# A change to a kernel

A Trainium2 kernel in Tile. Each change is traced through the code before it is run; then its result is given, and at the end why.

## The inputs

From the reference program:

~~~python
D_MODEL = 1024
BATCH = 1
SEQ = 256
DEPTH = 1
LRU_WIDTH = 512
LRU_BLOCKS = 8
LRU_BD = LRU_WIDTH // LRU_BLOCKS
LRU_C = 8.0
CONV_W = 4
DIFF_HEADS = 4
DIFF_HD = 64
DIFF_QBLK = 128
SWA_HEADS = 8
SWA_KV_HEADS = 2
SWA_GROUP = SWA_HEADS // SWA_KV_HEADS
SWA_HD = 64
WINDOW = 128
SWA_BLK = WINDOW
N_BRANCHES = 3
BRANCH_WIDTH = 512
REL_BUCKETS = 32
REL_MAX_DIST = 128
N_ATTN_HEADS = DIFF_HEADS + SWA_HEADS
N_EXPERTS = 32
TOP_K = 4
D_FF = 1024
SWIGLU_LIMIT = 7.0
SWIGLU_ALPHA = 1.702
MOE_BLK = 128
NORM_EPS = 1e-6
NEG_INF = -1e30
IN_SPLITS = (LRU_WIDTH, LRU_WIDTH,
             DIFF_HEADS * 2 * DIFF_HD, DIFF_HEADS * 2 * DIFF_HD, DIFF_HEADS * 2 * DIFF_HD,
             SWA_HEADS * SWA_HD, SWA_KV_HEADS * SWA_HD, SWA_KV_HEADS * SWA_HD,
             N_BRANCHES * D_MODEL)
IN_WIDTH = sum(IN_SPLITS)
MEM_LEN = 256
SSM_WIDTH = 512
SSM_GROUP = 16
SSM_GROUPS = SSM_WIDTH // SSM_GROUP
SSM_STATE = 64
DSA_HEADS = 8
DSA_HEAD_DIM = 64
IDX_HEADS = 4
IDX_DIM = 64
def setup_inputs(seed=0):
    out = dict(first_inputs(seed))
    for name, value in second_inputs(seed + 1).items():
        if name != "x":
            out[name + "_2"] = value
    return out
def setup_inputs(seed=0):
    import zlib
    import numpy as np
    out = dict(_drawn_inputs(seed))
    spreads = {}
    factors = {'norm_mix': 3.009,
     'lru_ba': 8.0,
     'lru_bx': 8.0,
     'diff_qnorm': 3.5,
     'diff_knorm': 8.0,
     'diff_subln': 3.221,
     'swa_qnorm': 6.079,
     'swa_knorm': 4.982,
     'swa_sinks': 5.72,
     'b1': 4.225,
     'b2': 5.015,
     'g_mem_2': 8.0,
     'lam_re_2': 200.0,
     'c_re_2': 175.616,
     'g_q_2': 30.292,
     'g_k_2': 28.281,
     'g_qm_2': 8.0,
     'g_km_2': 8.0,
     'b_expert_2': 34.092,
     'lam_im_2': 64.0,
     'log_dt_2': 64.0,
     'b_re_2': 64.0,
     'b_im_2': 64.0,
     'c_im_2': 64.0,
     'w_glu_2': 4.536,
     'g_ffn_2': 6.79,
     'b_group_2': 8.0}
    for name, (base, spread) in spreads.items():
        noise = np.random.default_rng([zlib.crc32(name.encode()), seed]).standard_normal(out[name].shape)
        drawn = base * np.exp(spread * noise) if base else spread * noise
        out[name] = jnp.asarray(drawn.astype(out[name].dtype))
    for name, factor in factors.items():
        out[name] = (out[name] * factor).astype(out[name].dtype)
    return out
~~~

## The kernel

This version passes the check below. Parts that the changes do not touch are left out, as marked.

~~~python
import math
from contextlib import ExitStack
import numpy as np
import concourse.bass as bass
import concourse.tile as tile
from concourse import mybir
from concourse._compat import with_exitstack
F32 = mybir.dt.float32
F32R = mybir.dt.float32r
BF = mybir.dt.bfloat16
I32 = mybir.dt.int32
AF = mybir.ActivationFunctionType
# ... lines 13 to 28 left out
GROUPS1 = [[(0, 0, 64), (1, 0, 32), (2, 0, 32)], *([(i, 0, 64), (i, 64, 32), (i + 1, 0, 32)] for i in range(3, 13, 2)),
           *([(i, 0, 64), (i + 1, 0, 32), (i + 2, 0, 32)] for i in range(13, 31, 3)), [(31, 0, 32)]]
def shape_constants():
# ... lines 32 to 51 left out
    return {k: np.asarray(v, np.float32) for k, v in parts.items()}, hot.reshape(33, 766).astype(np.float32)
# ... lines 53 to 59 left out
def lay_out(g):
    consts, hot = shape_constants()
    first = {"c": as_columns(g["c"]), "norm_mix": as_columns(g["norm_mix"]), "b_ada": as_columns(g["b_ada"]),
             **{n: v for n, v in consts.items() if n != "anti"}}
# ... lines 64 to 79 left out
    key = 31 - e + 100000 * (e == 0)
    rank, places = [None] * 32, [None] * 32
    order = {96: iter(range(1, 6)), 64: iter([0, *range(6, 12)]), 32: iter(range(12, 32))}
    for group in GROUPS1:
        for i, s0, m in group:
            places[i] = s0 + m
    for i, n in enumerate(places):
        rank[i] = next(order[n])
    route["key_row"], route["rank"], route["places"] = on_all(np.float32(key)), on_all(np.float32(rank)), on_all(np.float32(places))
    route["key_col"] = np.tile(np.float32(key).reshape(32, 1), (4, 1))
# ... lines 90 to 110 left out
def packed(g):
    packs, hot = lay_out(g)
    arrays = {n: np.concatenate(list(p.values()), 1) for n, p in packs.items()}
    spans = {}
    for n, p in packs.items():
        o = 0
        for k, v in p.items():
# ... lines 118 to 128 left out
def two_block_kernel(ctx: ExitStack, tc: tile.TileContext, A, spans, out, stop=None, dbg=None, only=None):
# ... lines 130 to 137 left out
    NRING = 2
    ring = ctx.enter_context(tc.tile_pool(name="ring", bufs=NRING))
    const = ctx.enter_context(tc.tile_pool(name="const", bufs=1))
    res = ctx.enter_context(tc.tile_pool(name="res", bufs=1))
    dram = ctx.enter_context(tc.tile_pool(name="dram", bufs=1, space=DRAM))
    rings = [[ring, NRING, 0, "ring"]]
    def chunk(parts):
        i = next((i for i, r in enumerate(rings) if r[2] < r[1]), None)
        if i is None:
            for r in rings:
                r[2] = 0
            i = 0
        rings[i][2] += 1
        w = rings[i][0].tile([128, 4096], F32, tag="w", name="w")
        for view, src in parts(w):
            nc.sync.dma_start(view, src)
        return w
    opened = {}
    def open_ring(name, n, side):
# ... lines 157 to 165 stand in the diff
    def load_cols(mat, c0, n):
        kt = mat.shape[0] // 128
        return chunk(lambda w: [(w[:, 0:kt * n].rearrange("p (k f) -> p k f", k=kt),
                                 mat[:, c0:c0 + n].rearrange("(k p) f -> p k f", p=128))])[:, 0:kt * n].rearrange("p (k f) -> p k f", k=kt)
    def column_blocks(mat, c0, n):
        w = load_cols(mat, c0, n)
        return [w[:, k, :] for k in range(w.shape[1])]
    def row_blocks(parts):
        w = chunk(lambda w: parts(w.rearrange("p (k f) -> p k f", k=4))).rearrange("p (k f) -> p k f", k=4)
        return [w[:, k, 512 * dc:512 * dc + 512] for dc in range(2) for k in range(4)]
    packs = {}
    def load_pack(pool, name, eng):
        packs[name] = pool.tile(list(A[name].shape), F32, name=name)
        eng.dma_start(packs[name], A[name])
    def C(name, k=0, n=1):
# ... lines 181 to 189 left out
    def rsqrt(pool, y, ms, scale, tag):
# ... lines 191 to 195 left out
        for _ in range(3):
# ... lines 197 to 199 left out
    def expm1_small(pool, q, s, x, tag):
        shape = list(x.shape)
# ... lines 202 to 214 left out
    def exp_small(pool, y, x, tag):
        q = pool.tile(list(x.shape), F32, tag=tag + "q", name=tag + "q")
        s = pool.tile(list(x.shape), F32, tag=tag + "s", name=tag + "s")
# ... lines 218 to 225 left out
    class Weights:
        def __init__(self, pool, depth, specs):
            self.pool, self.depth, self.ready, self.after = pool, depth, [], None
            self.blocks = self.all_blocks(specs)
        def fill(self):
            while len(self.ready) < self.depth:
                self.more((V, G)[len(self.ready) % 2])
# ... lines 233 to 235 left out
        def more(self, eng=V):
            w = next(self.blocks, None)
            if w is None:
                if self.after and len(self.after.ready) < self.after.depth:
# ... lines 240 to 243 left out
            self.ready.append((hi, lo))
        def product(self, ps, lhs, nk, done):
            hi, lo = lhs
            p = {}
            for h in range(0, nk, 4):
                for t in range(2):
                    for kk in range(4):
                        whi, wlo = self.ready[0 if t else kk]
# ... lines 252 to 257 left out
                        if t:
                            self.ready.pop(0)
# ... lines 260 to 263 left out
    class Lanes:
        def __init__(self, n):
            self.lanes, self.left = [[] for _ in range(n + 1)], {}
# ... lines 267 to 272 left out
        def step(self, lane, entry):
# ... lines 274 to 276 left out
            r = next(entry[1], self)
            if r is self:
# ... lines 279 to 282 left out
        def advance(self):
            for entry in list(self.lanes[-1]):
# ... lines 285 to 288 left out
        def until(self, *names):
            while any(self.left.get(n) for n in names):
                yield
        def run(self, main):
            for _ in main:
# ... lines 294 to 326 left out
    def mixer1(cx):
        ps = cx.enter_context(tc.tile_pool(name="psA", bufs=2, space=PSUM))
        tail = cx.enter_context(tc.tile_pool(name="tailA", bufs=1))
# ... lines 330 to 335 left out
        pa = main.enter_context(tc.tile_pool(name="pa1", bufs=1, side="right"))
# ... lines 337 to 356 left out
        with tc.tile_pool(name="t0", bufs=1, side="right") as t0:
# ... lines 358 to 396 left out
            for k in range(8):
                hk = t0.tile([128, 256], F32, tag="hk", name="hk", bufs=4)
                V.tensor_scalar(hk, xT[:, k, :], s1[:, k:k + 1], mc[:, k:k + 1], op0=OP.mult, op1=OP.add)
                act(hT[0][:, k, :], xT[:, k, :], AF.Identity, scale=s1[:, k:k + 1], bias=mc[:, k:k + 1])
# ... lines 401 to 403 left out
        pa = main.enter_context(tc.tile_pool(name="pa2", bufs=1, side="right"))
        sm = main.enter_context(tc.tile_pool(name="smA", bufs=2, side="right"))
# ... lines 406 to 452 left out
        lanes.add(2, "bias", bias_stream())
# ... lines 454 to 465 left out
        hb = pa.tile([128, 8], F32)
        def small_stream():
# ... lines 468 to 492 left out
            V.tensor_scalar(hb[:, 0:4], CW("lru_ba"), 0.5, None, op0=OP.mult)
            V.tensor_scalar(hb[:, 4:8], CW("lru_bx"), 0.5, None, op0=OP.mult)
# ... lines 495 to 511 left out
        ready = {}
# ... lines 513 to 545 left out
        def diff_stream(hp, b):
            yield from lanes.until("dq", "dk", "small")
            W = 128 * (b + 1)
            sc = [ps.tile([128, 2, 256], F32, tag="sc", name="sc") for _ in range(2)]
# ... lines 550 to 559 left out
            for m in range(2):
                for a in range(2):
                    act(s_[:, m, a, :W], s_[:, m, a, :W], AF.Exp, bias=mx[:, m, a:a + 1], accum_out=l[:, m, a:a + 1])
# ... lines 563 to 573 left out
            aT = sm.tile([128, 2, 2, 128], F32, tag="aT", name="aT", bufs=4)
            act(aT[:, :, :b + 1, :], pt[:, :, :b + 1, :], AF.Copy)
            yield 2
            po = ps.tile([128, 2, 128], F32, tag="o", name="po")
            for a in range(2):
                for kt in range(b + 1):
                    PE.matmul(po[:, a, :], aT[:, a, kt, :], dv[:, kt, 128 * (2 * hp + a):128 * (2 * hp + a) + 128],
                              start=(kt == 0), stop=(kt == b))
            on = sm.tile([128, 256], F32, tag="on", name="on")
# ... lines 583 to 589 left out
        def swa_stream(gp, b):
            yield from lanes.until("sq", "skv")
            W = 128 * (b + 1)
            sc = [ps.tile([128, 2, 256], F32, tag="sc", name="sc") for _ in range(2)]
# ... lines 594 to 610 left out
            for kv in range(2):
                for a in range(2):
                    act(s_[:, kv, a, :W], s_[:, kv, a, :W], AF.Exp, bias=mx[:, kv, a:a + 1], accum_out=l[:, kv, a:a + 1])
# ... lines 614 to 621 left out
            for a in range(2):
# ... lines 623 to 626 left out
                aT = sm.tile([128, 2, 2, 128], F32, tag="aT", name="aT", bufs=4)
                act(aT[:, :, :b + 1, :], pt[:, :, :b + 1, :], AF.Copy)
                aTs.append(aT)
# ... lines 630 to 638 left out
        def lru_stream():
# ... lines 640 to 650 left out
            for i in range(4):
# ... lines 652 to 654 left out
                act(ta[:, i, :], p[:, 0, :], AF.Tanh, scale=0.5, bias=hb[:, i:i + 1])
                act(ti[:, i, :], p[:, 1, :], AF.Tanh, scale=0.5, bias=hb[:, 4 + i:5 + i])
                act(ta[:, i, :], ta[:, i, :], AF.Tanh, scale=sp[:, i:i + 1], bias=sp[:, i:i + 1])
# ... lines 658 to 687 left out
        def main1():
            first = True
            for what, *at in PLAN1:
                if what == "gate":
                    yield from gate(*at)
                elif what == "up":
                    n, = at
                    yield from lanes.until(("lru", "diff", "swa")[n])
                    if n == 0:
                        pair("lru", 0)
                        for t in range(2):
                            split(*(x[:, :, 128 * t:128 * t + 128] for x in o["lru"]), ti[:, :, 128 * t:128 * t + 128])
                        yield from lanes.until("ada")
                        V.tensor_tensor(mc[:, 24:48], mc[:, 24:48], CW("b_ada")[:, 24:48], OP.add)
                        main.close()
# ... lines 703 to 708 stand in the diff
                            if n == 0 and dc and not i:
                                turn_merged(range(2))
                            yield
                    first = False
                else:
                    name, = at
                    yield from W.product(pj, hT, 8, lambda t, p: on_tm(name, t, p))
                    if name == "dv":
                        for hp in range(2):
                            lanes.add(hp, "diff", *(diff_stream(hp, b) for b in (1, 0)))
                    elif name == "skv":
                        for gp in range(2):
                            lanes.add(gp, "swa", *(swa_stream(gp, b) for b in (1, 0)))
                    elif name == "gr":
                        lanes.add(2, "lru", lru_stream())
# ... lines 724 to 730 left out
        for dc in range(2):
            def done(t, p):
# ... lines 733 to 735 left out
                E1["r"].piece(t, dc)
            for i, _ in enumerate(W.product(pj, hT, 8, done)):
                if (dc, i) == (0, 1):
                    E1["r"] = start_route1(ps)
                    b1_steps = split_b1()
                if (0, 1) <= (dc, i) <= (1, 0):
                    next(b1_steps)
                elif (dc, i) == (1, 1):
                    for _ in b1_steps:
                        pass
                    E1["r"].turn(0)
                elif (dc, i) == (1, 2):
                    E1["r"].product(0)
        if stop == "x1":
            dump(xres)
            return True
        E1["r"].turn(1)
        E1["r"].product(1)
        finish_route1(ps, E1["r"])
        if stop == "route":
# ... lines 756 to 761 stand in the diff
        m8 = pool.tile([128, 2, 8], F32, name=tag + "m8")
        rp = pool.tile([128, 2, n + 8 - ntop], F32, name=tag + "rp")
        sel = pool.tile([128, 2, n], F32, name=tag + "sel")
        V.memset(lg[:, :, n:], SENT)
        for t in range(2):
            V.max(m8[:, t, :], lg[:, t, :])
        V.memset(m8[:, :, ntop:], SENT)
        for t in range(2):
            V.match_replace(rp[:, t, :], m8[:, t, :], lg[:, t, :], GONE)
        V.tensor_scalar(sel, rp[:, :, 0:n], GONE, None, op0=OP.is_equal)
        return sel, m8
    class Route:
        def __init__(self, ps, pm, pr, w, n, gcol, grow, xT):
            self.ps, self.pm, self.pr, self.n, self.grow = ps, pm, pr, n, grow
            self.xT = xT
# ... lines 777 to 781 left out
            self.tri = pm.tile([128, 128], BF, name="tri")
            V.tensor_copy(self.tri, CW("strict"))
# ... lines 784 to 826 left out
                        for eng, sl in ((V, slice(0, 640)), (G, slice(640, 1024))):
                            eng.tensor_tensor(self.u[:, t, sl], self.u[:, t, sl], b[:, t, sl], OP.subtract)
                    yield
        def places(self, sel, tag, meanwhile):
            selb = self.selb = self.pr.tile([128, 2, 32], BF, name=tag + "selb")
            V.tensor_copy(selb, sel)
            p = self.ps.tile([128, 2, 32], F32, tag="tp", name=tag + "pp")
            PE.matmul(p[:, 0, :], self.tri, selb[:, 0, :], start=True, stop=True)
            PE.matmul(p[:, 1, :], self.tri, selb[:, 1, :], start=True, stop=False)
            PE.matmul(p[:, 1, :], self.one, selb[:, 0, :], start=False, stop=True)
            pn = self.ps.tile([128, 32], F32, tag="tp", name=tag + "pn")
            for t in range(2):
                PE.matmul(pn, self.one, selb[:, t, :], start=(t == 0), stop=(t == 1))
            next(meanwhile)
            pos = self.pm.tile([128, 2, 32], F32, name=tag + "pos")
# ... lines 842 to 848 stand in the diff
        start, end = (pm.tile([128, 32], F32, name=n) for n in ("start", "end"))
        n = pm.tile([1, 1], I32, name="n_over")
        for t in range(2):
            V.tensor_tensor(over[:, t, :], pos[:, t, :], cap, OP.subtract)
        V.tensor_tensor(start, cntb, cap, OP.subtract)
        V.tensor_scalar(start, start, 0.0, 1.0 / 32, op0=OP.max, op1=OP.mult)
        V.tensor_scalar(start, start, 0.5 - 1.0 / 64, None, op0=OP.add)
        V.tensor_scalar(start, start, RMAGIC, None, op0=OP.add)
        V.tensor_scalar(start, start, RMAGIC, None, op0=OP.subtract)
        V.tensor_tensor_scan(end, ones.to_broadcast([128, 32]), start, 0.0, op0=OP.mult, op1=OP.add)
# ... lines 859 to 865 stand in the diff
        acc = [[pso.tile([128, 512], F32, name=f"acc{j}{t}") for t in range(2)] for j in range(2)]
        iota = CW("iota256")
        def bank(tag):
            return psm.tile([128, 512], F32, tag=tag, name="p" + tag, bufs=t_bufs if tag == "t" else 1)
        def hot(oh, col, s0, m):
            for t in range(2):
                V.tensor_scalar(oh[:, t, :], iota[:, s0:s0 + m], col[:, t, :], None, op0=OP.is_equal)
            return oh
        def oh_tile(m, x):
            return mt.tile([128, 2, 64], BF, tag="oh" + x, name="oh")[:, :, 0:m]
        def xg_tile(m, x, bufs):
            return mt.tile([128, 512], F32, tag="xg" + x, name="xg", bufs=bufs)[:, 0:8 * m].rearrange("p (k m) -> p k m", k=8)
        def glu_tile(m, x):
            return mt.tile([128, w2_rows // 2], F32, tag="glu" + x, name="glu" + x)[:, 0:w2_rows * m // 128]
        def gather(oh, xg, m, tag):
            pg = bank(tag)[:, 0:8 * m].rearrange("p (k m) -> p k m", k=8)
            for k in range(8):
                for i in range(3):
                    for t in range(2):
                        PE.matmul(pg[:, k, :], block(hb[i][:, t, :], k), oh[:, t, :],
                                  start=(i == 0 and t == 0), stop=(i == 2 and t == 1))
            act(xg, pg, AF.Copy)
# ... lines 888 to 892 left out
        def turn(g, m, x, tag):
            nf = w2_rows * m // 128 // 128
# ... lines 895 to 897 left out
            aT = mt.tile([128, w2_rows // 256, 128], F32, tag="aT" + x, name="aT")
            h = max(nf // 2, 1)
            act(aT[:, 0:h], pt[:, 0:128 * h].rearrange("p (c n) -> p c n", n=128), AF.Copy)
            if nf > h:
                V.tensor_copy(aT[:, h:nf], pt[:, 128 * h:128 * nf].rearrange("p (c n) -> p c n", n=128))
            return aT
        def down(py, aT, w2, q, m):
            n2, dw = w2_rows // 128, 8 * m
            nf = n2 * m // 128
            for f in range(4 * q, 4 * q + 4):
                j, c = divmod(f, nf)
                for d in range(128 // m):
                    PE.matmul(py[m * d:m * d + m, 0:dw], aT[:, c, m * j:m * j + m], w2[:, f % 4, dw * d:dw * d + dw],
                              start=(f == 0), stop=(f == n2 - 1))
        def collect(ys, p0, py, m):
            dw = 8 * m
            for d in range(128 // m):
                o_, i_ = ys[p0:p0 + m, dw * d:dw * d + dw], py[m * d:m * d + m, 0:dw]
# ... lines 916 to 919 left out
        def combine(wT, ys, m, last=False):
            for t in range(2):
                for j in range(2):
                    PE.matmul(acc[j][t], wT[0:m, t, :], ys[0:m, 512 * j:512 * j + 512], start=False, stop=last)
        def overflow():
            over, start, end, n, ids = items
            at, col, wcol = (mt.tile(s, F32, name="ov" + x) for x, s in (("at", [128, 1]), ("col", [128, 2, 1]), ("wcol", [128, 2, 1])))
            row, tmp = (mt.tile([128, 32], F32, name="ov" + x) for x in ("row", "tmp"))
            one_e, base = (mt.tile([128, 1], F32, name="ov" + x) for x in ("e", "base"))
            e_int = mt.tile([1, 1], I32, name="ovint")
            woh = mt.tile([128, 2, 32], F32, name="ovwoh")
            wT = mt.tile([32, 2, 128], F32, name="ovwT")
            ys = mt.tile([128, 1024], F32, tag="xy", name="ovys")
            V.memset(at, 0.0)
            count = nc.values_load(n, engines=ALL, min_val=0, max_val=64, skip_runtime_bounds_check_because="1024 places fill at most 64 items")
            def picked(dst, src):
                V.tensor_tensor(tmp, src, row, OP.mult)
                V.tensor_reduce(dst, tmp, AX.X, OP.add)
            with tc.For_i(0, count, 1):
                V.tensor_scalar(row, start, at, None, op0=OP.is_le)
                V.tensor_scalar(tmp, end, at, None, op0=OP.is_gt)
                V.tensor_tensor(row, row, tmp, OP.mult)
                picked(one_e, ids)
                V.tensor_copy(e_int, one_e[0:1, :])
                picked(base, start)
                V.tensor_tensor(base, base, at, OP.subtract)
                for t in range(2):
                    picked(col[:, t, :], over[:, t, :])
                    picked(wcol[:, t, :], wt[:, t, :])
# ... lines 949 to 971 stand in the diff
            for i, s0, m in group:
                segs[i].append((gi, p0, s0, m))
                p0 += m
        m0 = segs[0][0][3]
        xg = xg_tile(m0, "", 2)
        gather(hot(oh_tile(m0, ""), (pos if pos0 is None else pos0)[:, :, 0:1], 0, m0), xg, m0, "u")
        for t in range(2):
            for j in range(2):
                PE.matmul(acc[j][t], tri[:, 0:1].to_broadcast([128, 128]), hb[0][:, 0, 0:512], start=True, stop=False)
        pend = gnow = None
# ... lines 982 to 988 stand in the diff
            ab = psm.tile(up_shape, F32, tag="ab", name="ab")
            m0 = segs[e][0][3]
            mx = segs[e][1][3] if len(segs[e]) > 1 else 0
            for gi, p0, s0, m in segs[e]:
                if gi != gnow:
                    gnow, rows_ = gi, sum(x[2] for x in groups[gi])
                    woh, wT, ys = (mt.tile(shape, F32, tag=tag, name=tag)
                                   for tag, shape in (("woh", [128, 2, 128]), ("wT", [128, 2, 128]), ("ys", [128, 1024])))
                for t in range(2):
                    V.tensor_scalar(woh[:, t, p0:p0 + m], iota[:, s0:s0 + m], pos[:, t, e:e + 1], wt[:, t, e:e + 1],
                                    op0=OP.is_equal, op1=OP.mult)
            p0, px = segs[e][0][1], segs[e][-1][1]
            g = glu_tile(m0, "")
            if mx:
                s0 = segs[e][1][2]
                ohx, xgx, gx = hot(oh_tile(mx, "x"), pos[:, :, e:e + 1], s0, mx), xg_tile(mx, "x", 1), glu_tile(mx, "x")
            if e < 31:
                mn = segs[e + 1][0][3]
                oh = hot(oh_tile(mn, ""), pos[:, :, e + 1:e + 2], 0, mn)
            for q in range(n_up):
                if q == n_up - 1 and mx:
                    up_part(abx, xgx, wc[q], q, mx)
                    bias(abx, e, mx)
                up_part(ab, xg, wc[q], q, m0)
# ... lines 1013 to 1015 left out
                if mx and q < n_up - 1:
                    up_part(abx, xgx, wc[q], q, mx)
            bias(ab, e, m0)
            if mx:
                glu(mt, abx, gx, mx)
            glu(mt, ab, g, m0)
            if e < 31:
                xg = xg_tile(mn, "", 2)
                gather(oh, xg, mn, "u")
# ... lines 1025 to 1028 left out
                weights_T(woh, wT, 128, "t")
                pend = (wT, ys, rows_)
            aT = turn(g, m0, "", "t")
            py = bank("t")
            if beside:
                beside(e)
            if mx:
                aTx = turn(gx, mx, "x", "u")
                pyx = bank("u")
            for q in range(len(w2)):
                parts = [(py, aT, w2[q], q, m0)] + ([(pyx, aTx, w2[q], q, mx)] if mx else [])
                for part in parts if q % 2 else parts[::-1]:
                    down(*part)
            if mx:
                collect(ys, px, pyx, mx)
            collect(ys, p0, py, m0)
# ... lines 1045 to 1050 stand in the diff
        combine(*pend, last=True)
        return acc, mt
    E1 = {}
    def setup_experts1():
        E1["stack"] = cx = new_stack()
        pm = cx.enter_context(tc.tile_pool(name="pm", bufs=1, side="right"))
        b1p = pm.tile([96, 2048], BF)
        b2s = pm.tile([32, 1024], F32)
        nc.sync.dma_start(b2s, A["b2"][0])
        E1["route"] = new_stack()
        pr = E1["route"].enter_context(tc.tile_pool(name="pr", bufs=1, side="right"))
        load_pack(pr, "route", nc.sync)
        xT = pr.tile([128, 8, 256], F32)
        b1f = xT[0:96].rearrange("p a b -> p (a b)")
        for i in range(3):
            nc.sync.dma_start(b1f[32 * i:32 * i + 32, :], A["b1"][0])
        E1.update(pm=pm, pr=pr, xT=xT, b1f=b1f, b1p=b1p, b2s=b2s)
    def split_b1():
        b1f, b1p = E1["b1f"], E1["b1p"]
# ... lines 1070 to 1081 left out
    def start_route1(ps):
        pm, pr = E1["pm"], E1["pr"]
# ... lines 1084 to 1086 left out
        route = Route(ps, pm, pr, w, 32, gn, grow, E1["xT"])
# ... lines 1088 to 1099 left out
    def finish_route1(ps, route):
# ... lines 1101 to 1107 left out
        parts = route.split3("hb")
        next(parts)
        sel, m8 = top_mask(pr, lg, 4, 32, "r1")
        pos, pn = route.places(sel, "s1", parts)
        key = pr.tile([128, 32], F32)
        V.scalar_tensor_tensor(key, pn, 32.0, CW("key_row"), op0=OP.mult, op1=OP.add)
# ... lines 1114 to 1121 left out
        V.tensor_scalar(perm, key[0:32, :], keyc[:, 0:1], None, op0=OP.is_gt)
# ... lines 1123 to 1139 left out
        wt1 = pm.tile([128, 2, 32], F32)
        for t in range(2):
            act(wt1[:, t, :], lg[:, t, 0:32], AF.Exp, bias=nm[:, t:t + 1])
        next(parts)
        V.tensor_tensor(wt1, wt1, sel, OP.mult)
        sw = pr.tile([128, 2], F32)
        V.tensor_reduce(sw, wt1, AX.X, OP.add)
        V.reciprocal(sw, sw)
        V.tensor_tensor(wt1, wt1, sw.unsqueeze(2).to_broadcast([128, 2, 32]), OP.mult)
        for _ in parts:
            pass
        pT = ps.tile([32, 2, 128], F32, tag="tp", name="pwt")
        for t in range(2):
            PE.transpose(pT[:, t, :], wt1[:, t, :], ident)
# ... lines 1154 to 1156 left out
        for t in range(2):
            PE.transpose(pp[:, t, :], pos[:, t, :], ident)
# ... lines 1159 to 1167 left out
        items = overflow_items(pm, cnts, pos1, CW("places"), ids, one_col)
        E1.update(pos0=pos, pos=pos1, items=items, ids=id_int, b1sel=b1sel, e_col=e_col, wt=w1t, wtT=wtT, hb=route.parts, tri=route.tri)
# ... lines 1170 to 1173 left out
    def experts1(cx):
        b1p, b2s, b1sel, hb, wt1, pos, wtT = (E1[n] for n in ("b1p", "b2s", "b1sel", "hb", "wt", "pos", "wtT"))
        xsel = E1["pm"].tile([96, 1], BF)
        cx.push(E1["stack"].pop_all())
        def loads(i):
            e = i
            if isinstance(i, int) and i:
                e = nc.values_load(E1["ids"][0:1, i:i + 1], engines=(ET.SP,), min_val=0, max_val=31, skip_runtime_bounds_check_because="an expert's number")
            for q in range(4):
                yield E1["ahead"].pop(0) if E1["ahead"] else load_w1(e, q)
            for j in range(2):
                w = chunk(lambda w: [(w.rearrange("p (k f) -> p k f", k=4),
                                      A["w2"][0][e][512 * j:512 * j + 512, :].rearrange("(k p) f -> p k f", p=128))])
                yield w.rearrange("p (k f) -> p k f", k=4)
        def up_part(ab, xg, w, q, m):
            nt, nb = 128 // m, m // 32
            for kk in range(2):
                k = 2 * q + kk
                for b in range(nb):
                    for j in range(nt):
                        c0 = 512 * (nb * j + b)
                        PE.matmul(ab[m * j:m * j + m, 512 * b:512 * b + 512], xg[:, k, :], w[:, kk, c0:c0 + 512], start=(k == 0), stop=False)
        def bias(ab, i, m):
            if isinstance(i, int):
                col = b1sel[:, i:i + 1]
            else:
                col = xsel
                V.tensor_scalar(col, E1["e_col"][0:96, :], i[0:96, :], None, op0=OP.is_equal)
            nt, nb = 128 // m, m // 32
            for b in range(nb):
                for j in range(nt):
                    c0 = 512 * (nb * j + b)
                    PE.matmul(ab[m * j:m * j + m, 512 * b:512 * b + 512], col.to_broadcast([96, m]), b1p[:, c0:c0 + 512],
                              start=False, stop=True)
        def glu(mt, ab, g, m):
            nb = m // 32
            n = 256 * nb
            v = ab[:, 0:512 * nb].rearrange("p (f two) -> p two f", two=2)
            l = mt.tile([128, 512], F32, tag="gs", name="gs")[:, 0:n]
# ... lines 1213 to 1217 left out
        def add_b2(acc):
            for t in range(2):
                for j in range(2):
                    PE.matmul(acc[j][t], wtT[:, t, :], b2s[:, 512 * j:512 * j + 512], start=False, stop=False)
        prep = []
        def between(e, bank, acc, mt):
            if e == 16:
                add_b2(acc)
            if e == 16:
                close_ring("ring2b")
                prep.append(prepare2(bank))
                prep.append(next(prep[0]))
            if e == 29:
                gate_rows(bank, mt)
            some(e)
        def gate_rows(bank, mt):
            E1["gf"] = gf = mt.tile([128, 1024], F32, tag="xy", name="gf")
            for j in range(2):
                p = bank("u")
                for k in range(4):
                    PE.matmul(p[:, 128 * k:128 * k + 128], mc[:, 40 + 4 * j + k:41 + 4 * j + k].to_broadcast([128, 128]),
                              ident, start=True, stop=True)
                act(gf[:, 512 * j:512 * j + 512], p, AF.Copy)
        def some(e):
            if prep and e >= 17:
                n = V.count
                while V.count - n < (4 if prep[1] is None else 12) and prep[1] != "end":
                    prep[1] = next(prep[0], "end")
        def beside(e):
            some(e)
# ... lines 1248 to 1254 stand in the diff
                xv = xres[:, t, 512 * j:512 * j + 512]
                tmp = mt.tile([128, 512], F32, tag="gs", name="gs")
                V.tensor_tensor(tmp, acc[j][t], E1["gf"][:, 512 * j:512 * j + 512], OP.mult)
                V.tensor_tensor(xv, xv, tmp, OP.add)
        cx.close()
        close_ring("ring2a")
        if stop in ("x2", "moe1_few"):
            dump(xres)
            return True
    def reduce_angle(n, r, ang):
        V.tensor_scalar(n, ang, 1.0 / TWO_PI, RMAGIC, op0=OP.mult, op1=OP.add)
        V.tensor_scalar(n, n, RMAGIC, None, op0=OP.subtract)
        V.scalar_tensor_tensor(r, n, -PI_1, ang, op0=OP.mult, op1=OP.add)
        V.scalar_tensor_tensor(r, n, -PI_2, r, op0=OP.mult, op1=OP.add)
        V.scalar_tensor_tensor(r, n, -PI_3, r, op0=OP.mult, op1=OP.add)
    def sin_cos(sn, cs, r, half=3.1415925, scale=1.0):
# ... lines 1271 to 1274 left out
        act(cs, cs, AF.Copy, scale=-2.0, bias=1.0)
# ... lines 1276 to 1288 left out
    def prepare2(bank):
# ... lines 1290 to 1381 left out
        ang, n_, sn, cs = (c1.tile([128, 2, 32]) for _ in range(4))
# ... lines 1383 to 1401 left out
        dt, xr_, thr, q_, s2, em1, sn2, cm, nre, nim, den, cre, cim = (v16() for _ in range(13))
# ... lines 1403 to 1445 left out
        l1r, l1i, l2r, l2i, dre, dim = (v16() for _ in range(6))
# ... lines 1447 to 1495 left out
        same = c1.tile([128, 64])
# ... lines 1497 to 1517 left out
    def mixer2(cx):
        if "stack" not in M2:
            with tc.tile_pool(name="psp", bufs=1, space=PSUM) as psp:
                for _ in prepare2(lambda tag: psp.tile([128, 512], F32, tag=tag, name=tag)):
                    pass
        kmT, vm, rt, cmax, decay, BT, tab, CP, KT = (M2[n] for n in ("kmT", "vm", "rt", "cmax", "decay", "BT", "tab", "CP", "KT"))
        ps = cx.enter_context(tc.tile_pool(name="psC", bufs=2, space=PSUM))
        main = new_stack()
        pa = main.enter_context(tc.tile_pool(name="pc1", bufs=1, side="right"))
# ... lines 1527 to 1556 left out
        with tc.tile_pool(name="t1", bufs=1, side="right") as t1:
# ... lines 1558 to 1573 left out
        pa = main.enter_context(tc.tile_pool(name="pc2", bufs=1, side="right"))
        sm = main.enter_context(tc.tile_pool(name="smC", bufs=2, side="right"))
# ... lines 1576 to 1642 left out
        def index_stream(t):
            yield from lanes.until("t:idx")
            sc = [ps.tile([128, 2, 256], F32, tag="sc", name="sc") for _ in range(2)]
# ... lines 1646 to 1667 left out
        def soft(s_, mx):
            l = sm.tile([128, 2, 2], F32, tag="l", name="l")
            for j in range(2):
                for a in range(2):
                    act(s_[1][:, j, a, :], s_[0][j][:, a, :], AF.Exp, bias=mx[:, j, a:a + 1], accum_out=l[:, j, a:a + 1])
# ... lines 1673 to 1676 left out
        def turn(s_):
            out_ = []
            for a in range(2):
# ... lines 1680 to 1683 left out
                aT = sm.tile([128, 2, 2, 128], F32, tag="aT", name="aT", bufs=4)
                act(aT, pt, AF.Copy)
                out_.append(aT)
            return out_
        def dsa_stream(ip, t):
            yield from lanes.until("t:q")
            sc = [ps.tile([128, 2, 256], F32, tag="sc", name="sc") for _ in range(2)]
# ... lines 1691 to 1710 left out
        def mem_stream(t):
            yield from lanes.until("t:qm")
            sc = [ps.tile([128, 2, 256], F32, tag="sc", name="sc") for _ in range(2)]
# ... lines 1714 to 1732 left out
        def ssm_stream(ut):
            yield from lanes.until("t:u")
            py = ps.tile([128, 2, 128], F32, tag="py", name="py", bufs=1)
            for q in range(2):
# ... lines 1737 to 1762 left out
                def project(q=q, half=half, z=z):
                    for h in range(2):
                        PE.matmul(py[half, h, :], KT[half, 2 * ut + h, :], uS[half, 2 * ut + h, :], start=True, stop=False)
                        for c in range(2):
                            PE.matmul(py[half, h, :], CP[:, c, 4 * ut + 2 * h + q].rearrange("p t c -> p (t c)"), z[:, h, c, 0:128], start=False, stop=(c == 1))
# ... lines 1768 to 1774 left out
            y = py.rearrange("p a b -> p (a b)")
# ... lines 1776 to 1815 left out
        def main3():
            first = True
            for what, *at in PLAN2:
                if what == "gate":
                    yield from gate(*at)
                elif what == "up":
# ... lines 1822 to 1825 left out
                    for dc in range(2):
                        for i, _ in enumerate(branch(n, dc, first)):
# ... lines 1828 to 1845 left out
                        lanes.add(0, "dsa", *(dsa_stream(ip, t) for t in range(2) for ip in range(2)))
        T = {}
        def start_tail():
            M2.pop("stack").close()
            T["stack"] = new_stack()
            tl = T["stack"].enter_context(tc.tile_pool(name="tailC", bufs=1))
            blocks = [column_blocks(A["w_out_2"][0], 512 * dc, 512) for dc in range(2)]
            used_up()
            T["w"] = W.after = Weights(tl, 5, [lambda dc=dc: blocks[dc] for dc in range(2)])
            T["m"] = [tl.tile([128, 8, 256], F32R, name=f"mT{i}") for i in range(2)]
            T["x"] = tl.tile([128, 2, 1024], F32, name="xin")
            G.dma_start(T["x"], x2)
        def turn_merged(part):
            transpose_feats(ps, merged, lambda k, i_: split(T["m"][0][:, k, :], T["m"][1][:, k, :], i_), part)
        lanes.run(main3())
# ... lines 1861 to 1866 stand in the diff
        for dc in range(2):
            def done(t, p):
                sl = slice(512 * dc, 512 * dc + 512)
                V.scalar_tensor_tensor(xres[:, t, sl], p, 0.5, T["x"][:, t, sl], op0=OP.mult, op1=OP.add)
                route.piece(t, dc)
            for i, _ in enumerate(T["w"].product(pj, T["m"], 8, done)):
                if (dc, i) == (1, 1):
                    route.turn(0)
                elif (dc, i) == (1, 2):
                    route.product(0)
        if stop == "x3":
            dump(xres)
            return True
        route.turn(1)
        route.product(1)
        finish_route2(ps, route)
        if stop == "route2":
            return True
# ... lines 1885 to 1890 stand in the diff
        E2["stack"], E2["route"] = new_stack(), new_stack()
        pm = E2["stack"].enter_context(tc.tile_pool(name="pn", bufs=1, side="right"))
        pr = E2["route"].enter_context(tc.tile_pool(name="pq", bufs=1, side="right"))
        load_pack(pr, "route2", nc.sync)
        gbc = pr.tile([128, 1024], F32)
        base = A["g_ffn_2"]
        nc.sync.dma_start(gbc, bass.AP(tensor=base.tensor, offset=base.offset, ap=[[0, 128], [1, 1024]]))
        E2.update(pm=pm, pr=pr, gbc=gbc)
    def start_route2(ps):
        return Route(ps, E2["pm"], E2["pr"], CW("w_route").rearrange("p (k e) -> p k e", k=8), 36, CW("g_ffn_2"), E2["gbc"], E2["pr"].tile([128, 8, 256], F32, name="xT"))
    def finish_route2(ps, route):
        pm, pr, u = route.pm, route.pr, route.u
        lg = pr.tile([128, 2, 36], F32)
        route.logits(lg, CW("b_route"))
        for t in range(2):
            V.tensor_scalar(u[:, t, :], u[:, t, :], route.rs[:, t:t + 1], None, op0=OP.mult)
        parts = route.split3("hc")
        next(parts)
# ... lines 1909 to 1917 left out
        pos, pn = route.places(sel, "s2", parts)
        cap = pr.tile([128, 32], F32)
        V.memset(cap, 32.0)
        items = overflow_items(pm, pn, pos, cap, CW("iota256")[:, 0:32], one_col)
# ... lines 1922 to 1926 left out
        wt = pm.tile([128, 2, 32], F32)
        for t in range(2):
            act(ge[:, t, :], gl[:, t, 0:4], AF.Exp, bias=nm[:, 0, t:t + 1], accum_out=gate[:, t:t + 1])
            act(wt[:, t, :], el[:, t, 0:32], AF.Exp, bias=nm[:, 1, t:t + 1])
        next(parts)
        V.reciprocal(gate, gate)
        V.tensor_tensor(wt, wt, sel, OP.mult)
        sw = pr.tile([128, 2], F32)
        V.tensor_reduce(sw, wt, AX.X, OP.add)
        V.reciprocal(sw, sw)
        V.scalar_tensor_tensor(sw, sw, 0.5, gate, op0=OP.mult, op1=OP.mult)
        V.tensor_tensor(wt, wt, sw.unsqueeze(2).to_broadcast([128, 2, 32]), OP.mult)
        for _ in parts:
            pass
        E2.update(pos=pos, items=items, wt=wt, hb=route.parts, tri=route.tri)
    def experts2(cx):
        if not E2:
            open_ring("ring3a", 4, "right")
            open_ring("ring3b", 3, "left")
            setup_experts2()
            with tc.tile_pool(name="psS", bufs=2, space=PSUM) as ps:
# ... lines 1948 to 1954 left out
            E2["route"].close()
        hb, wt, pos, items = (E2[n] for n in ("hb", "wt", "pos", "items"))
        cx.push(E2["stack"].pop_all())
        def loads(e):
            for q in range(2):
                w = chunk(lambda w: [(w.rearrange("p (g k f) -> p g k f", k=4, g=2)[:, i, :, :],
                                      A[nm][0][e][512 * q:512 * q + 512, :].rearrange("(p k) f -> p k f", k=4))
                                     for i, nm in enumerate(("w_gate_2", "w_up_2"))])
                yield w.rearrange("p (g k f) -> p k g f", k=4, g=2)
            w = chunk(lambda w: [(w.rearrange("p (k f) -> p k f", k=4), A["w_down_2"][0][e].rearrange("(k p) f -> p k f", p=128))])
            yield w.rearrange("p (k f) -> p k f", k=4)
        def up_part(gu, xg, w, q, m):
            fw = 4 * m
            gu = gu[:, 0:2 * fw].rearrange("p (g f) -> p g f", g=2)
            for kk in range(4):
                k = 4 * q + kk
                for j in range(128 // m):
                    PE.matmul(gu[m * j:m * j + m], xg[:, k, :], w[:, kk, :, fw * j:fw * j + fw], start=(k == 0), stop=(k == 7))
        def glu(mt, gu, hid, m):
            fw = 4 * m
            gu = gu[:, 0:2 * fw].rearrange("p (g f) -> p g f", g=2)
            act(hid, gu[:, 0], AF.Tanh, scale=0.5)
# ... lines 1977 to 1983 stand in the diff
                xv = xres[:, t, 512 * j:512 * j + 512]
                V.tensor_tensor(xv, xv, acc[j][t], OP.add)
            nc.sync.dma_start(out[0, 128 * t:128 * t + 128, :], xres[:, t, :])
    for part in (mixer1, experts1, mixer2, experts2):
        if only and part.__name__ not in only:
            continue
        with new_stack() as cx:
            if part(cx):
                break
    for st in reversed(stacks):
        st.close()
_INS = ['x', 'w_ada', 'w_in', 'rel_bias', 'w_branch', 'w_out', 'w1', 'b1', 'w2', 'b2', 'mem_2', 'positions_2', 'w_in_2',
        'w_glu_2', 'w_mem_kv_2', 'w_up_ssm_2', 'w_up_dsa_2', 'w_up_mem_2', 'w_out_2', 'g_ffn_2', 'w_gate_2', 'w_up_2', 'w_down_2']
_OUTS = [((1, 256, 1024), 'float32')]
def kernel(**inputs):
# ... lines 1999 to 2003 left out
    for name, a in {**{n: inputs[n] for n in _INS}, **packs}.items():
# ... lines 2005 to 2013 left out
~~~

## The check

Each version is built for the chip and then run in the instruction-level simulator with its race detector on. The run must end, and the outputs must be finite and agree with the reference within bounds. A version can fail by a data race, a semaphore race, a deadlock, NaN or inf, wrong values, a read of memory that it has not written, or a refusal by the build. The simulator fills memory that was never written with NaN and refuses most reads of bytes that still belong to an earlier tile. Tile gives a tile its slot at its first write; tiles of one tag take their slots in the order in which the code first writes them, while other ready work may be reordered; a deadlock over slots is found when the kernel is built. The race detector takes semaphore waits and drains, with what follows from them, as order. Queue order serves between TensorE's matmuls and transposes, except in the row-tile case below; on another engine it does not order a compute instruction's write after an earlier compute instruction's read, whatever the distance. It also counts as data races, when nothing orders them, two engines on one PSUM bank and 32-partition quadrant, reads included; two matmuls from different row tiles of one tiling mode into one bank and quadrant; and two Pool instructions in which different Q7 cores both read or both write the same 16 partitions, the cores being counted from each operand's start partition. A wait on an engine's compute instruction covers its earlier compute instructions. Most reads of SBUF or PSUM bytes last written under another tensor's name are refused, padding included.

## Change 1, to the kernel above

~~~diff
--- before.py
+++ after.py
@@ -157,9 +157,15 @@
         opened[name] = new_stack()
         pool = opened[name].enter_context(tc.tile_pool(name=name, bufs=n, side=side, reuse_waits="tile"))
         rings.append([pool, n, 0, name])
+    def to_front(name):
+        rings.sort(key=lambda r: r[3] != name)
     def used_up():
         for r in rings:
             r[2] = r[1]
+    def free_up(name):
+        for r in rings:
+            if r[3] == name:
+                r[2] = 0
     def close_ring(name):
         opened.pop(name).close()
         rings[:] = [r for r in rings if r[3] != name]
@@ -703,6 +709,7 @@
                         out_blocks.extend(column_blocks(A["w_out"][0], 512 * dc, 512) for dc in range(2))
                         used_up()
                         open_ring("ring2a", 4, "right")
+                        to_front("ring2a")
                         E1["ahead"] = [load_w1(0, 0)]
                     for dc in range(2):
                         for i, _ in enumerate(branch(n, dc, first)):
@@ -756,6 +763,7 @@
             return True
         cx.close()
         E1["route"].close()
+        free_up("ring")
         open_ring("ring2b", 3, "left")
     SENT, GONE = -2e38, -3e38
     def top_mask(pool, lg, ntop, n, tag):
@@ -842,7 +850,6 @@
             V.scalar_tensor_tensor(pos, p, 1.0, sel, op0=OP.add, op1=OP.mult)
             V.tensor_scalar(pos, pos, -1.0, None, op0=OP.add)
             return pos, pn
-    AT = 2
     ALL = (ET.PE, ET.Activation, ET.DVE, ET.Pool, ET.SP)
     def overflow_items(pm, cntb, pos, cap, ids, ones):
         over = pm.tile([128, 2, 32], F32, name="over")
@@ -859,7 +866,7 @@
         V.tensor_tensor(start, end, start, OP.subtract)
         V.tensor_copy(n, end[0:1, 31:32])
         return over, start, end, n, ids
-    def static_phase(cx, name, hb, tri, wt, pos, items, groups, loads, n_up, w2_rows, up_part, bias, glu, up_shape, t_bufs, ahead, block, between=None, beside=None, finale=None, pos0=None):
+    def static_phase(cx, name, hb, tri, wt, pos, items, groups, loads, n_up, w2_rows, up_part, bias, glu, up_shape, t_bufs, block, between=None, beside=None, finale=None, pos0=None, AT=14):
         pso = cx.enter_context(tc.tile_pool(name="psO" + name, bufs=1, space=PSUM))
         psm = cx.enter_context(tc.tile_pool(name="psM" + name, bufs=1, space=PSUM))
         mt = cx.enter_context(tc.tile_pool(name="mt" + name, bufs=1, side="right"))
@@ -949,23 +956,26 @@
                     V.scalar_tensor_tensor(col[:, t, :], base, 32.0, col[:, t, :], op0=OP.mult, op1=OP.add)
                     V.tensor_scalar(woh[:, t, :], iota[:, 0:32], col[:, t, :], wcol[:, t, :], op0=OP.is_equal, op1=OP.mult)
                 e = nc.values_load(e_int, engines=(ET.SP,), min_val=0, max_val=31, skip_runtime_bounds_check_because="an expert's number")
-                wc = list(loads(e))
+                kept, rings[:] = list(rings), rings[-1:]
+                wc = loads(e)
                 xg = xg_tile(32, "", 2)
                 gather(hot(oh_tile(32, ""), col, 0, 32), xg, 32, "u")
                 ab = bank("t")
                 for q in range(n_up):
-                    up_part(ab, xg, wc[q], q, 32)
+                    up_part(ab, xg, next(wc), q, 32)
                 bias(ab, one_e, 32)
                 g = glu_tile(32, "")
                 glu(mt, ab, g, 32)
                 weights_T(woh, wT, 32, "u")
                 aT = turn(g, 32, "", "u")
                 py = bank("t")
-                for q in range(len(wc) - n_up):
-                    down(py, aT, wc[n_up + q], q, 32)
+                for q in range(w2_rows // 512):
+                    down(py, aT, next(wc), q, 32)
+                rings[:] = kept
                 collect(ys, 0, py, 32)
                 combine(wT, ys, 32)
                 V.tensor_scalar(at, at, 1.0, None, op0=OP.add)
+            rings[-1][2] = 0
         segs = [[] for _ in range(32)]
         for gi, group in enumerate(groups):
             p0 = 0
@@ -982,7 +992,7 @@
         weights = (w for e in range(32) for w in loads(e))
         ready, each = [], n_up + w2_rows // 512
         for e in range(32):
-            while len(ready) < each + (ahead if e <= AT else 0) and e < 31 or len(ready) < each:
+            while len(ready) < each:
                 ready.append(next(weights))
             wc = [ready.pop(0) for _ in range(each)]
             w2 = wc[n_up:]
@@ -1045,6 +1055,8 @@
             if between:
                 between(e, bank, acc, mt)
             if e == AT:
+                assert rings[0][2] in (0, rings[0][1]) and rings[-1][2] in (0, rings[-1][1])
+                ready += [next(weights) for _ in range(sum(r[1] for r in rings[:-1]))]
                 overflow()
         if finale:
             finale(bank, mt)
@@ -1248,7 +1260,7 @@
         def finale(bank, mt):
             for _ in prep[0]:
                 pass
-        acc, mt = static_phase(cx, "1", hb, E1["tri"], wt1, pos, E1["items"], GROUPS1, loads, 4, 1024, up_part, bias, glu, [128, 1024], 1, 3,
+        acc, mt = static_phase(cx, "1", hb, E1["tri"], wt1, pos, E1["items"], GROUPS1, loads, 4, 1024, up_part, bias, glu, [128, 1024], 1,
                                lambda h, k: h[:, 128 * k:128 * k + 128], between, beside, finale, E1["pos0"])
         for j in range(2):
             for t in range(2):
@@ -1861,6 +1873,7 @@
         T["w"].fill()
         main.close()
         open_ring("ring3a", 4, "right")
+        to_front("ring3a")
         setup_experts2()
         turn_merged(range(2, 4))
         route = start_route2(ps)
@@ -1885,6 +1898,7 @@
         cx.close()
         E2["route"].close()
         T["stack"].close()
+        free_up("ring")
         open_ring("ring3b", 3, "left")
     E2 = {}
     def setup_experts2():
@@ -1977,7 +1991,7 @@
             V.scalar_tensor_tensor(hid, hid, 1.0, gu[:, 0], op0=OP.add, op1=OP.mult)
             V.tensor_tensor(hid, hid, gu[:, 1], OP.mult)
         groups = [[(4 * i + j, 0, 32) for j in range(4)] for i in range(8)]
-        acc, mt = static_phase(cx, "2", hb, E2["tri"], wt, pos, items, groups, loads, 2, 512, up_part, lambda *_: None, glu, [128, 512], 2, 6,
+        acc, mt = static_phase(cx, "2", hb, E2["tri"], wt, pos, items, groups, loads, 2, 512, up_part, lambda *_: None, glu, [128, 512], 2,
                                lambda h, k: h.rearrange("p (q m k) -> p q k m", q=2, k=4)[:, k // 4, k % 4, :])
         for t in range(2):
             for j in range(2):
~~~

### Trace

1. The diff, in order.
   - `to_front(name)` stable-sorts `rings`. `free_up(name)` zeroes one ring's count.
   - In `main1` and before `setup_experts2`, ring2a or ring3a moves to the front. Before ring2b or ring3b opens, `free_up("ring")` runs.
   - The outer `AT = 2` becomes a parameter `AT=14`, and `ahead` goes from the signature and both calls.
   - `overflow()` narrows `rings` to its last entry, draws weights lazily from `loads(e)`, restores the list, then zeroes the last ring's count.
   - The prefetch `while` keeps only `len(ready) < each`. At `e == AT`, an assertion and a prefetch of `sum(r[1] for r in rings[:-1])` chunks come before `overflow()`.
   - Memory touched: only the 16 KiB `w` slots (4096 fp32 per partition) of the rings, and the point at which the overflow loop touches `acc`, banks t/u and the `mt` tags. No pool grows.

2. Call binding. The new order is `up_shape, t_bufs, block, between, beside, finale, pos0, AT`. Call "1" gives `[128, 1024], 1, lambda, between, beside, finale, E1["pos0"]`. Call "2" gives `[128, 512], 2, lambda`. Both bind. No printed line still reads `ahead` as a name or the outer `AT`.

3. Ring counts up to experts1. `used_up()` makes ring (2,2). After opening and `to_front`, the list is [ring2a 0/4, ring 2/2]. `load_w1(0, 0)` takes ring2a 1. `loads` takes at most four from `E1["ahead"]` for expert 0 before it moves to w2. Four fit ring2a without a reset. After `free_up("ring")` and the opening, the list is [ring2a, ring 0/2, ring2b 0/3]. Whatever share of the four was early, the sequence is one round robin of nine beginning at ring2a slot 0.

4. Does `free_up("ring")` hand out bytes in use? The count is only bookkeeping. The slots belong to the pool, and a third tile of tag `w` in "ring" still waits for its predecessor's release. The two `w_out` chunks are last read by the splits made during mixer1's `W.product(pj, hT, 8, done)` calls, which are written before expert 0's w2 loads. Those w2 DMAs wait for that release, and nothing in it needs them.

5. Running experts 0 to 14 in phase 1, with each = 4 + 1024//512 = 6.
   - Expert 0: chunks 0-3 in ring2a, 4-5 in ring.
   - Expert 1: chunks 6-8 in ring2b, then the reset and 9-11 in ring2a.
   - Expert 14: chunks 84-89. 84 mod 9 = 3, the fourth ring2a tile; 85, 86 in ring; 87-89 in ring2b.
   - At e = 14, 90 chunks are taken and 90 = 10·9, so the counts are 4/4, 2/2, 3/3. The assertion holds.

6. A chunk drawn between `used_up()` and experts1 for something other than w1 would shift this count and trip the assertion. The bodies of `branch` and of printed-as-omitted 724-730 are not visible. Nothing shown does so, and `out_blocks` is filled before `used_up()`. This stays a residual risk.

7. The prefetch. `sum` = 4+2 = 6. The first call finds no free ring and resets all, then fills ring2a 4 and ring 2 with chunks 90-95, all of expert 15. ring2b stays 0/3. The predecessors of those slots were read by experts 13 and 14, whose PE instructions are already written, so every wait has an earlier provider.

8. The loop body in phase 1. `rings[-1:]` is ring2b, the same list object. Calls q0, q1, q2 take 3; q3 finds none, resets, and reuses q0's slot; the two w2 chunks follow. Can SP and PE block each other? `up_part(ab, xg, next(wc), q, 32)` for q = 0 is written before q3's DMA is drawn, and it needs only q0. q3 waits for PE's q0 reads, w2[0] for q1's, w2[1] for q2's. Each is served by PE work depending on earlier loads only. No cycle arises. Under the former `list(loads(e))`, six tiles would have been first-written before any reader.

9. Back edge. The loop's default edge is drain and barriers, so iteration two's q0 write into ring2b follows iteration one's reads. Register `e` is read on SP for all six DMAs and rewritten only in the next iteration. `E1["ahead"]` is empty by then, and `e` is not a Python int, so no `ids` load is taken.

10. Do the six held tiles disturb the loop? They live in ring2a and ring, which the body never asks for while `rings` is narrowed. Their only wait is expert 15's reading after the loop. Slots inside the loop come from ring2b alone, so the live tiles cannot be awaited there.

11. The `mt` tags at e = 14. GROUPS1 has (13,64),(14,32),(15,32), so `woh` and `ys` are half filled and live across the loop. `overflow` uses "ovwoh", "ovwT" and tag "xy" instead. The xg gathered for expert 15 holds one of two "xg" slots and the body takes the other. `oh`, `glu` and `aT` of expert 14 were last read by the gather, `turn` and `down` written before. The expert's x-half tiles are untouched. Tag "xy" is next used at e = 29.

12. PSUM. `combine(wT, ys, 32)` adds with `start=False` into `acc`, opened by the starting products before the experts. The PSUM rule that matmuls without `first_mm` add where the bit is set holds at expert 14 as at 2, since no `start=True` touches `acc` between. Banks t and u are free after `collect`. `last=True` comes at the very end.

13. After the loop. `rings[:] = kept` restores the list and `rings[-1][2] = 0` gives 4/4, 2/2, 0/3. Expert 15 uses `ready`. Expert 16 takes ring2b 3, then the reset and ring2a 3. `between(16)` then closes ring2b with 3/4, 0/2 left. Expert 17 takes ring2a's fourth, two of ring, then ring2a 1-3, whose holders are expert 16's q3 and w2, already read.

14. Could `prepare2`'s chunks now starve an expert? The two rings remain a round robin of six slots; chunk k waits on chunk k-6. Only the phase moves, and the distance does not. The inner lines of `prepare2` are unprinted, so its tiles' lifetimes cannot be followed further.

15. Phase 2, each = 2+1 = 3. `free_up("ring")` and the openings give [ring3a 0/4, ring 0/2, ring3b 0/3]. At e = 14, 45 = 5·9 chunks: all full, the assertion holds. The prefetch of 6 covers experts 15 and 16. The loop draws exactly three from ring3b, without reuse. Expert 17 then draws from ring3b. The total is 96 chunks and the generator yields 96, so no `StopIteration`. Phase 1 yields 192 likewise. The `n_up=2` draws plus `w2_rows // 512` = 1 match the generator.

16. Tail blocks of phase 2 sit in "ring" after `used_up()`. ring3b opens on the left after `T["stack"].close()`, as before. Its first tiles wait through the pool.

17. Weighing. No access is left without a Tile dependency. The riskiest new accesses are the in-loop ring2b reuses by q3 and w2; `up_part(ab, xg, next(wc), q, 32)`, writing each reader before the reusing DMA, closes them. The remaining doubt is the assertion against chunk calls in omitted lines, and the phase shift under `prepare2`. The forecast is that the version passes.

Verdict before the run: it passes the check (chance of passing: 80 in 100).

### Result

The version passed the check. It also gave the right result on a Trainium2 chip.

## Why change 1 passed

A near version deadlocked:

~~~text
DeadlockException: Deadlock detected!
Tile w_6678 (needed by I-6557, BassTileLoopBlock from kernel.py::945) is waiting for a slot of tag 'w' (without tag= or offset=, a tile's tag is its name) of pool 'ring2a' (bufs=4); all of that tag's slots are held by w_6526, w_6528, w_6530, w_6532.
If the tiles on a line above must be live at the same time, raise bufs= for their tag or give some of them another tag.
  line 2024, in kernel: with tile.TileContext(nc) as tc:
~~~

From that version to this one:

~~~diff
--- before.py
+++ after.py
@@ -957,6 +957,5 @@
                     V.tensor_scalar(woh[:, t, :], iota[:, 0:32], col[:, t, :], wcol[:, t, :], op0=OP.is_equal, op1=OP.mult)
                 e = nc.values_load(e_int, engines=(ET.SP,), min_val=0, max_val=31, skip_runtime_bounds_check_because="an expert's number")
-                for r in rings:
-                    r[2] = 0 if r is rings[-1] else r[1]
+                kept, rings[:] = list(rings), rings[-1:]
                 wc = loads(e)
                 xg = xg_tile(32, "", 2)
@@ -973,4 +972,5 @@
                 for q in range(w2_rows // 512):
                     down(py, aT, next(wc), q, 32)
+                rings[:] = kept
                 collect(ys, 0, py, 32)
                 combine(wT, ys, 32)
~~~

The easiest place to break is the overflow loop's fourth weight chunk in phase 1. Before `overflow()`, `ready += [next(weights) for _ in range(sum(r[1] for r in rings[:-1]))]` fills `ring2a` (4) and `ring` (2) with expert 15's six chunks. Their readers are written after the loop. The body itself needs 4 + 1024//512 = 6 chunks, and only `ring2b`'s three slots are free for it.

`kept, rings[:] = list(rings), rings[-1:]` leaves `chunk` one ring to see. The fourth draw finds it full, resets it and returns to `ring2b`, whose first tile `up_part(ab, xg, next(wc), q, 32)` has already read. `rings[:] = kept` restores the list afterwards.

The near version drew lazily too, but only marked the other rings full. Its fourth draw found no free ring, so `chunk` reset every count and took index 0, which `to_front("ring2a")` had made `ring2a`. The message fits: `w_6678`, needed by the loop block, waits for a slot of `ring2a`, whose four slots are held. The holders are likely the first four prefetched chunks. They are released only by reads after the loop, and the loop cannot be scheduled without the slot. That a full count does not survive `chunk`'s reset is a rule of the code; the blocked slot comes from the message.

The trace in hindsight. The forecast was right. Step 10 decided it: the body "never asks for" `ring2a` or `ring` while `rings` is narrowed. Steps 7 and 8 gave the numbers: six chunks held, six drawn through three slots. Two side remarks are inexact. Step 6 says that an extra chunk would trip the assertion, but it reads only the first and last counts, so a shift that leaves the front ring full and the last at 0 passes it. Step 11 calls `woh` half filled, while experts 13 and 14 fill 64 + 32 = 96 of its 128 places. Neither bears on the forecast. Step 17 is incomplete: it credits `up_part(ab, xg, next(wc), q, 32)` for the reuse, yet the near version had that line and deadlocked; the narrowing is needed.

The result settles the doubt of steps 6 and 17: 90 = 10·9 and 45 = 5·9 chunks leave the counts as the assertion wants, so left-out lines do not upset it. It also settles step 14's doubt about `prepare2`. Steps 3, 4, 6, 13 and 14 rested partly on left-out lines.

To carry over. When prefetched tiles stay live across a loop whose body draws more chunks than its free ring has slots, follow the allocator through its wrap-around: marking other rings full does not protect them if the reset clears every count, and each reused slot's reader must depend on earlier loads only.
